# Output projection of the mixer as three rounded float32r products, with operand parts overlaid on ring and arena memory

A Trainium2 kernel in raw Bass, reviewed for correctness before it was run.

## The reference

~~~python
import math
import jax, jax.numpy as jnp
from jax import lax
import numpy as np
D_MODEL = 1024
BATCH = 1
SEQ = 512
DEPTH = 1
HEAD_DIM = 64
SB_HEADS = 8
SB_WIDTH = SB_HEADS * HEAD_DIM
RW_HEADS = 8
RW_WIDTH = RW_HEADS * HEAD_DIM
DECAY_LORA = 64
ICLR_LORA = 64
GATE_LORA = 160
N_BRANCHES = 2
SHIFT_WIDTH = 3 * RW_WIDTH + DECAY_LORA + ICLR_LORA + GATE_LORA
IN_COLS = 3 * SB_WIDTH + SHIFT_WIDTH + N_BRANCHES * D_MODEL
N_GROUPS = 4
EXPERTS_PER_GROUP = 8
N_EXPERTS = N_GROUPS * EXPERTS_PER_GROUP
TOP_K_IN_GROUP = 2
D_EXPERT = 512
Q_BLOCK = 128
NORM_EPS = 1e-6
GN_EPS = 64e-5
L2_EPS = 1e-12
kernel_name = 'hybrid_stickbreak_rwkv7_hmoe_block'
def rmsnorm(x, g):
    xf = x.astype(jnp.float32)
    inv = lax.rsqrt(jnp.mean(xf * xf, axis=-1, keepdims=True) + NORM_EPS)
    return (xf * inv).astype(x.dtype) * g
def stick_breaking_attention(q, k, v):
    seq_len = q.shape[2]
    scale = 1.0 / math.sqrt(q.shape[-1])
    outs = []
    for i in range(seq_len // Q_BLOCK):
        q0 = i * Q_BLOCK
        n_keys = q0 + Q_BLOCK
        qb = q[:, :, q0:n_keys].astype(jnp.float32)
        kb = k[:, :, :n_keys].astype(jnp.float32)
        vb = v[:, :, :n_keys].astype(jnp.float32)
        z = jnp.einsum('bhqd,bhkd->bhqk', qb, kb) * scale
        t_idx = q0 + jnp.arange(Q_BLOCK)[:, None]
        s_idx = jnp.arange(n_keys)[None, :]
        strict = s_idx < t_idx
        log_keep = jnp.where(strict, jax.nn.log_sigmoid(-z), 0.0)
        later = lax.cumsum(log_keep, axis=3, reverse=True) - log_keep
        att = jnp.where(strict, jnp.exp(jax.nn.log_sigmoid(z) + later), 0.0)
        outs.append(jnp.einsum('bhqk,bhkd->bhqd', att, vb).astype(v.dtype))
    return jnp.concatenate(outs, axis=2)
def token_shift(p, mu):
    prev = jnp.pad(p[:, :-1], ((0, 0), (1, 0), (0, 0)))
    return p + mu * (prev - p)
def rwkv7_time_mix(cols, shift_mu, w0, w_decay_up, a0, w_iclr_up, w_gate_up, k_k, k_a, r_k, lnx_w, lnx_b):
    b, s, _ = cols.shape
    xs = token_shift(cols, shift_mu)
    r, k, v, wd, ad, gd = jnp.split(
        xs, [RW_WIDTH, 2 * RW_WIDTH, 3 * RW_WIDTH, 3 * RW_WIDTH + DECAY_LORA,
             3 * RW_WIDTH + DECAY_LORA + ICLR_LORA], axis=-1)
    w = -jax.nn.softplus(-(w0 + jnp.tanh(wd) @ w_decay_up)) - 0.5
    decay = jnp.exp(-jnp.exp(w.astype(jnp.float32)))
    a = jax.nn.sigmoid(a0 + ad @ w_iclr_up)
    g = jax.nn.sigmoid(gd) @ w_gate_up
    kk = k * k_k
    k = k * (1.0 + (a - 1.0) * k_a)
    def heads(t):
        return t.astype(jnp.float32).reshape(b, s, RW_HEADS, HEAD_DIM)
    r_h, k_h, v_h, a_h, kk_h, dec_h = heads(r), heads(k), heads(v), heads(a), heads(kk), heads(decay)
    kk_h = kk_h / jnp.maximum(jnp.sqrt(jnp.sum(kk_h * kk_h, axis=-1, keepdims=True)), L2_EPS)
    vec_a = -kk_h
    vec_b = kk_h * a_h
    def step(state, inp):
        r_t, dec_t, k_t, v_t, a_t, b_t = inp
        sa = jnp.einsum('bhvk,bhk->bhv', state, a_t)
        state = (state * dec_t[:, :, None, :] + sa[..., None] * b_t[:, :, None, :]
                 + v_t[..., None] * k_t[:, :, None, :])
        return state, jnp.einsum('bhvk,bhk->bhv', state, r_t)
    tm = lambda t: jnp.moveaxis(t, 1, 0)
    state0 = jnp.zeros((b, RW_HEADS, HEAD_DIM, HEAD_DIM), jnp.float32)
    _, y = lax.scan(step, state0, (tm(r_h), tm(dec_h), tm(k_h), tm(v_h), tm(vec_a), tm(vec_b)))
    y = jnp.moveaxis(y, 0, 1)
    mean = jnp.mean(y, axis=-1, keepdims=True)
    var = jnp.mean(jnp.square(y - mean), axis=-1, keepdims=True)
    yn = ((y - mean) * lax.rsqrt(var + GN_EPS)).reshape(b, s, RW_WIDTH)
    yn = yn * lnx_w.astype(jnp.float32) + lnx_b.astype(jnp.float32)
    bonus = jnp.sum(r_h * k_h * r_k.astype(jnp.float32), axis=-1, keepdims=True) * v_h
    out = (yn + bonus.reshape(b, s, RW_WIDTH)) * g.astype(jnp.float32)
    return out.astype(cols.dtype)
def hybrid_mixer(h, w_in, gate_bias, shift_mu, w0, w_decay_up, a0, w_iclr_up, w_gate_up,
                 k_k, k_a, r_k, lnx_w, lnx_b, w_o_sb, w_o_rw, w_out):
    b, s, _ = h.shape
    p = h @ w_in
    q, k, v, rw_cols, gate_logits = jnp.split(
        p, [SB_WIDTH, 2 * SB_WIDTH, 3 * SB_WIDTH, 3 * SB_WIDTH + SHIFT_WIDTH], axis=-1)
    to_bhsd = lambda t: t.reshape(b, s, SB_HEADS, HEAD_DIM).transpose(0, 2, 1, 3)
    y_sb = stick_breaking_attention(to_bhsd(q), to_bhsd(k), to_bhsd(v))
    y_sb = y_sb.transpose(0, 2, 1, 3).reshape(b, s, SB_WIDTH)
    y_rw = rwkv7_time_mix(rw_cols, shift_mu, w0, w_decay_up, a0, w_iclr_up, w_gate_up,
                          k_k, k_a, r_k, lnx_w, lnx_b)
    gates = jax.nn.sigmoid(gate_logits + gate_bias)
    g_sb, g_rw = jnp.split(gates, 2, axis=-1)
    merged = g_sb * (y_sb @ w_o_sb) + g_rw * (y_rw @ w_o_rw)
    return merged @ w_out
def hierarchical_moe(h, w_group, w_router, w_up1, w_up3, w_down):
    b, s, d = h.shape
    t = h.reshape(b * s, d)
    n = t.shape[0]
    group_logits = (t @ w_group).astype(jnp.float32)
    group_prob = jax.nn.softmax(group_logits, axis=-1)
    group_sel = jnp.argmax(group_logits, axis=-1)
    group_w = jnp.max(group_prob, axis=-1, keepdims=True)
    expert_logits = (t @ w_router).astype(jnp.float32).reshape(n, N_GROUPS, EXPERTS_PER_GROUP)
    in_group = jnp.einsum('nge,ng->ne', expert_logits, jax.nn.one_hot(group_sel, N_GROUPS, dtype=jnp.float32))
    top_p, top_i = lax.top_k(jax.nn.softmax(in_group, axis=-1), TOP_K_IN_GROUP)
    top_p = top_p / jnp.sum(top_p, axis=-1, keepdims=True)
    expert_ids = group_sel[:, None] * EXPERTS_PER_GROUP + top_i
    combine = jnp.sum(jax.nn.one_hot(expert_ids, N_EXPERTS, dtype=jnp.float32)
                      * (group_w * top_p)[..., None], axis=1).astype(t.dtype)
    y = jnp.zeros_like(t)
    for e in range(N_EXPERTS):
        hid = jax.nn.silu(t @ w_up1[e]) * (t @ w_up3[e])
        y = y + combine[:, e:e + 1] * (hid @ w_down[e])
    return y.reshape(b, s, d)
def setup_inputs(seed: int = 0) -> dict:
    key = jax.random.key(seed)
    ks = jax.random.split(key, 32)
    f32 = jnp.float32
    L = DEPTH
    def nrm(k, shape, scale):
        return jax.random.normal(k, shape, f32) * scale
    return {
        'x': nrm(ks[0], (BATCH, SEQ, D_MODEL), 1.0),
        'c': nrm(ks[1], (BATCH, D_MODEL), 1.0),
        'w_mod': nrm(ks[2], (L, D_MODEL, 6 * D_MODEL), 0.5 * D_MODEL ** -0.5),
        'b_mod': nrm(ks[3], (L, 6 * D_MODEL), 0.01),
        'norm_gains': 1.0 + nrm(ks[4], (L, 4, D_MODEL), 0.02),
        'w_in': nrm(ks[5], (L, D_MODEL, IN_COLS), D_MODEL ** -0.5),
        'gate_bias': nrm(ks[6], (L, N_BRANCHES * D_MODEL), 0.01),
        'shift_mu': jax.random.uniform(ks[7], (L, SHIFT_WIDTH), f32),
        'w0': nrm(ks[8], (L, RW_WIDTH), 0.5),
        'w_decay_up': nrm(ks[9], (L, DECAY_LORA, RW_WIDTH), 0.5 * DECAY_LORA ** -0.5),
        'a0': nrm(ks[10], (L, RW_WIDTH), 0.1),
        'w_iclr_up': nrm(ks[11], (L, ICLR_LORA, RW_WIDTH), ICLR_LORA ** -0.5),
        'w_gate_up': nrm(ks[12], (L, GATE_LORA, RW_WIDTH), GATE_LORA ** -0.5),
        'k_k': 0.85 + nrm(ks[13], (L, RW_WIDTH), 0.05),
        'k_a': 1.0 + nrm(ks[14], (L, RW_WIDTH), 0.05),
        'r_k': nrm(ks[15], (L, RW_HEADS, HEAD_DIM), 0.1),
        'lnx_w': 1.0 + nrm(ks[16], (L, RW_WIDTH), 0.02),
        'lnx_b': nrm(ks[17], (L, RW_WIDTH), 0.01),
        'w_o_sb': nrm(ks[18], (L, SB_WIDTH, D_MODEL), SB_WIDTH ** -0.5),
        'w_o_rw': nrm(ks[19], (L, RW_WIDTH, D_MODEL), RW_WIDTH ** -0.5),
        'w_out': nrm(ks[20], (L, D_MODEL, D_MODEL), D_MODEL ** -0.5),
        'w_group': nrm(ks[21], (L, D_MODEL, N_GROUPS), D_MODEL ** -0.5),
        'w_router': nrm(ks[22], (L, D_MODEL, N_EXPERTS), D_MODEL ** -0.5),
        'w_up1': nrm(ks[23], (L, N_EXPERTS, D_MODEL, D_EXPERT), D_MODEL ** -0.5),
        'w_up3': nrm(ks[24], (L, N_EXPERTS, D_MODEL, D_EXPERT), D_MODEL ** -0.5),
        'w_down': nrm(ks[25], (L, N_EXPERTS, D_EXPERT, D_MODEL), D_EXPERT ** -0.5),
    }
def reference(x, c, w_mod, b_mod, norm_gains, w_in, gate_bias, shift_mu, w0, w_decay_up, a0,
              w_iclr_up, w_gate_up, k_k, k_a, r_k, lnx_w, lnx_b, w_o_sb, w_o_rw, w_out,
              w_group, w_router, w_up1, w_up3, w_down):
    for l in range(DEPTH):
        mod = jax.nn.silu(c) @ w_mod[l] + b_mod[l]
        sh1, sc1, gt1, sh2, sc2, gt2 = [m[:, None, :] for m in jnp.split(mod, 6, axis=-1)]
        h = rmsnorm(x, norm_gains[l, 0]) * (1.0 + sc1) + sh1
        y = hybrid_mixer(h, w_in[l], gate_bias[l], shift_mu[l], w0[l], w_decay_up[l], a0[l],
                         w_iclr_up[l], w_gate_up[l], k_k[l], k_a[l], r_k[l], lnx_w[l], lnx_b[l],
                         w_o_sb[l], w_o_rw[l], w_out[l])
        x = x + gt1 * rmsnorm(y, norm_gains[l, 1])
        h = rmsnorm(x, norm_gains[l, 2]) * (1.0 + sc2) + sh2
        y = hierarchical_moe(h, w_group[l], w_router[l], w_up1[l], w_up3[l], w_down[l])
        x = x + gt2 * rmsnorm(y, norm_gains[l, 3])
    return x
_drawn_inputs = setup_inputs
def setup_inputs(seed=0):
    import zlib
    import numpy as np
    out = dict(_drawn_inputs(seed))
    spreads = {}
    factors = {'gate_bias': 7.372, 'k_k': 4.407, 'lnx_w': 3.122, 'lnx_b': 8.0}
    for name, (base, spread) in spreads.items():
        noise = np.random.default_rng([zlib.crc32(name.encode()), seed]).standard_normal(out[name].shape)
        drawn = base * np.exp(spread * noise) if base else spread * noise
        out[name] = __import__('jax').numpy.asarray(drawn.astype(out[name].dtype))
    for name, factor in factors.items():
        out[name] = (out[name] * factor).astype(out[name].dtype)
    return out
~~~

## The kernel before

This version passed the check below.

Parts that the change does not touch are left out, as marked.

~~~python
from contextlib import ExitStack
import numpy as np
import concourse.bass as bass
from concourse import mybir
F32 = mybir.dt.float32
F32R = mybir.dt.float32r
I32 = mybir.dt.int32
ALU = mybir.AluOpType
ACT = mybir.ActivationFunctionType
AX = mybir.AxisListType.X
P = 128
T = 512
D = 1024
KD = D // P
NT = T // P
W = 512
FT = W // P
HD = 64
NH = 8
C = 64
NCH = T // C
E = 32
EG = 8
NG = 4
CAP = 64
NSET = 3
LOOPED = 30
MAXO = 18
MAXB = LOOPED + MAXO + (E - LOOPED)
NOWHERE = 4096
DECAY = float(np.exp(-0.5))
BIG = 1e30
COL_Q, COL_K, COL_V = 0, W, 2 * W
COL_RW = 3 * W
COL_LORA = COL_RW + 3 * W
N_LORA = 288
COL_GATE = COL_LORA + N_LORA
OFF = [0, 512, 1024, 896]
WID = [T - P * j for j in range(NT)]
ZW = 1280
# ... lines 41 to 43 left out
CONST = {}
# ... lines 45 to 48 left out
NCONST = _at
NEARLY = CONST["ntri"][0]
_rows = [("mu", 15), ("w0", 4), ("a0", 4), ("kk", 4), ("ka", 4), ("rk", 4), ("lnw", 4), ("lnb", 4), ("gb", 16),
         ("bl", 32), ("gl", 24)]
NROW = sum(w for _, w in _rows)
_pw = _rows + [("c", 8), ("bmod", 16), ("g0", 8), ("silc", 8), ("omka", 4), ("A1", 8), ("SH1", 8), ("ss", 16), ("rs", 16),
               ("modc", 32)]
PAR = {}
# ... lines 57 to 60 left out
NPAR = _at
# ... lines 62 to 90 left out
def build(nc, x, c, w_mod, b_mod, gains, w_in, gate_bias, shift_mu, w0, w_decay_up, a0, w_iclr_up, w_gate_up,
# ... lines 92 to 94 left out
    with ctx:
        def sb(name, shape, dt=F32):
            return ctx.enter_context(nc.sbuf_tensor(name, shape, dt))
        def sem(name):
            return ctx.enter_context(nc.semaphore(name))
        h2_dram = nc.dram_tensor("h2_rows", [T, D], F32, kind="Internal").ap()
        mod_dram = nc.dram_tensor("late_rows", [4, D], F32, kind="Internal").ap()
        ye_dram = nc.dram_tensor("choice_rows", [2 * T * 2, D // 2], F32, kind="Internal").ap()
        cst = sb("cst", [P, NCONST])
        par = sb("par", [P, NPAR])
        wr = sb("wr", [P, KD, NG + E])
        with (nc.sbuf_tensor("w_parts", [P, 2, 2, KD, P], F32R) as w_parts,
              nc.sbuf_tensor("between0", [P, 2 * 4096 + 3 * 2048], F32), nc.sbuf_tensor("h_upper", [P, KD, T], F32R) as h_hi,
              nc.sbuf_tensor("between1", [P, 2048], F32), nc.sbuf_tensor("h_lower", [P, KD, T], F32R) as h_lo):
            pass
        ring = sb("ring", [P, 3, 4096])
        with nc.sbuf_tensor("below", [P, 10 * 2048], F32), nc.sbuf_tensor("sp_parts", [P, 4, ZW], F32R) as sp_parts:
            pass
        arena = sb("arena", [P, 17, 2048])
        hT = arena[:, 15:17, :].rearrange("p a (k t) -> p (a k) t", t=T)
        tri_r = sb("tri_r", [P, 2, P], F32R)
        prow = sb("prow", [NROW, P])
        raw = sb("raw", [P, 2, T + 1])
        PC = sb("PC", [P, FT * NCH])
        ST = sb("ST", [P, 2, FT * HD])
        SDZ = sb("SDZ", [P, 2, FT * HD])
        SD, Zs = SDZ[:, 0, :], SDZ[:, 1, :]
        SAs = sb("SAs", [P, 2, FT * HD])
        rt = sb("rt", [P, 2048 // 4])
        routf = sb("routf", [P, 16])
        idx_i = sb("idx_i", [CAP, MAXB], I32)
# ... lines 126 to 129 left out
        ps = ctx.enter_context(nc.psum_tensor("ps", [P, 8, 512], F32))
# ... lines 131 to 154 left out
        AR = S(s_AR, 2).rearrange("p (f c a t) -> p f c a t", f=FT, c=NCH, a=2)
        lora = S(s_lora, 1).rearrange("p (a t) -> p a t", a=4)
        tok = {i: arena[:, i, :].rearrange("p (c f d) -> p c f d", c=NCH, f=FT) for i in (s_Vt, s_Bt, s_Kt, s_H)}
        chk = {i: arena[:, i, :].rearrange("p (f c t) -> p f c t", f=FT, c=NCH)
               for i in (s_MT, s_X, s_XT, s_Mak, s_Mrb, s_Mrk, s_W, s_B, s_Kd)}
        eb = S(s_scr, 3)
        e_buf, l_buf = ([eb[:, ZW * i:ZW * i + ZW] for i in (j, j + 1)] for j in (0, 2))
        sp_lo, sp_hi = ([sp_parts[:, i, :] for i in (j, j + 1)] for j in (0, 2))
        z_of = [psf[:, 1536 * i:1536 * i + ZW] for i in range(2)]
        merged = ring[:, 0, :].rearrange("p (k t) -> p k t", k=KD)
        rows = S(s_rows, 2).rearrange("p (m n) -> p m n", m=4)
        x1 = S(s_x1, 2).rearrange("p (t n) -> p t n", t=NT)
        xin, xn = x1, S(s_rows, 2).rearrange("p (t n) -> p t n", t=NT)
        acc_e = S(5, 1).rearrange("p (b n) -> p b n", b=2)
        silp = rt[:, 0:32 * KD].rearrange("p (k m) -> p k m", k=KD)
        acc_l = [raw[:, 0, 0:512], raw[:, 1, 0:512]] + [a[:, :, :].rearrange("p b n -> p (b n)") for a in (ST, SAs, SDZ)]
        acc_l += [rt[:, :], S(12, 1)[:, 1024:1536], S(12, 1)[:, 1536:2048]]
        y_late = S(2, 1).rearrange("p (t n) -> p t n", t=NT)
        y_early = S(13, 1)[:, 0:1024].rearrange("p (b n) -> p b n", b=2)
        squares = S(12, 1)[:, 1024:2048]
        shift_wr = rt[:, 0:KD * (NG + E)].rearrange("p (k n) -> p k n", k=KD)
        shift_row = rt[:, 470:470 + NG + E]
        h2tok = S(5, 1).rearrange("p (b n) -> p b n", b=2)
        osb = raw[:, :, 1:T + 1]
        gates_rw = ring[:, 2, :].rearrange("p (k t) -> p k t", k=KD)
        gated = S(5, 1)[:, 0:1024].rearrange("p (b n) -> p b n", b=2)
        eset_up = [(ring[:, 0, :], ring[:, 1, :]), (S(8, 2), S(10, 2)), (S(0, 2), S(15, 2))]
        eset_down = [(ring[:, 2, 0:2048], ring[:, 2, 2048:4096]), (S(6, 1), S(7, 1)), (S(2, 1), S(5, 1))]
        hrow = [S(14, 1)[0:CAP, 0:D], S(14, 1)[0:CAP, D:2 * D], S(13, 1)[0:CAP, D:2 * D]]
        hgT = S(12, 1)[:, 0:512].rearrange("p (k s) -> p k s", k=KD)
        yo = S(12, 1)[:, 512:2048].rearrange("p (b n) -> p b n", b=NSET)
        sil, hid, hidT = (S(13, 1)[:, 256 * i:256 * i + 256] for i in range(3))
        def whole(t):
            return ps[:, FIN_BANK[t]:FIN_BANK[t] + 2, :]
        def up_pair(u, k):
            if u == 0:
# ... lines 191 to 252 left out
        UP_BANK, DOWN_BANK = (2, 3, 6), (4, 5, 7)
# ... lines 254 to 256 left out
        FIN_BANK = (6, 2, 0, 4)
        out_stored = sem("out_stored")
        N_SMALL = 4
        FILL_ATT = 2
        LATE_BANK = (2, 3, 4, 5, 2, 3, 2, 3)
        GRAM_FILL = (1, 2)
        GR_PART = 6
        GN_BANK = (0, 1, 6, 7, 4, 5, 0, 1)
        HP_BANK = (0, 1, 6, 7)
# ... lines 266 to 289 left out
        def used_by(n):
# ... lines 291 to 294 left out
            return {"LORA": (w_split, 3), "CK": (w_split, 7), "CR": (w_split, 11), "CV": (w_split, 15), "AQ": (pa_done, 31),
                    "AK": (pa_done, 35), "AV": (pa_done, 39), "GS0": (mix_done, 2), "GS1": (mix_done, 4),
                    "GS2": (mix_done, 6), "GS3": (mix_done, 8), "OSB": (mix_done, 16), "GR0": (mix_done, 18),
                    "GR1": (mix_done, 20), "GR2": (mix_done, 22), "GR3": (mix_done, 24)}[name]
        def arrived(eng, name):
            n = chunk_names.index(name)
            eng.wait_ge(ring_in[slot_of[n]], 16 * slot_of[:n + 1].count(slot_of[n]))
        def ring_place(n):
# ... lines 303 to 305 left out
            return ring[:, :, :].rearrange("p s n -> p (s n)")[:, at:at + chunk_table[n][2]]
        def chunk(name, k):
            return ring_place(chunk_names.index(name)).rearrange("p (k n) -> p k n", k=k)
        up1 = w_up1.rearrange("o e (p k) n -> p (o e) (k n)", k=KD)
        up3 = w_up3.rearrange("o e (p k) n -> p (o e) (k n)", k=KD)
        dn = w_down.rearrange("o e (h p j) n -> p (o e) h (j n)", p=P, j=2)
        esrc = [up1, up3, dn]
        def load_expert(eng, u, m, e):
            if m < 2:
                for i in range(2):
# ... lines 316 to 334 left out
        def _(sp):
            sp.wait_ge(params_in, 16 * N_SMALL)
            for n, (name, src, width, sl) in enumerate(chunk_table):
# ... lines 338 to 354 left out
                    sp.wait_ge(yc_done, NCH)
                    sp.wait_ge(zc_evac, NCH)
                if name == "WO0":
                    sp.wait_ge(sb_gated, KD)
                    sp.wait_ge(rows_moved, 16)
                    for m in range(4):
                        if m in (0, 3):
                            sp.dma_start(rows[:, 0, :] if m == 0 else row_out, mod_dram[m, :].partition_broadcast(P)).then_inc(rows_moved, 16)
                        else:
                            sp.dma_start(V(("SH1", "A1")[m - 1]), mod_dram[m, :].rearrange("(p k) -> p k", k=KD)).then_inc(rows_moved, 16)
                sp.dma_start(ring_place(n).rearrange("p (k n) -> p k n", k=src.shape[1]), src).then_inc(ring_in[sl], 16)
            sp.wait_ge(merged_ready, KD)
            load_expert(sp, 0, 2, 0)
            sp.wait_ge(mix_done, 4 * KD)
            load_expert(sp, 1, 0, 1)
            load_expert(sp, 1, 1, 1)
            sp.wait_ge(y_done, NT)
            load_expert(sp, 1, 2, 1)
            sp.wait_ge(y_done, 2 * NT)
            load_expert(sp, 0, 0, 0)
            load_expert(sp, 0, 1, 0)
            first = lambda i, m: esrc[i][:, bass.ds(2, 1), 2048 * m:2048 * m + 2048].rearrange("p a n -> p (a n)")
            first_down = dn[:, bass.ds(2, 1), :, :].rearrange("p a k n -> p (a k) n")
            sp.wait_ge(x1_ready, 2 * NT)
            for m in range(2):
                sp.dma_start(eset_up[2][0][:, 2048 * m:2048 * m + 2048], first(0, m)).then_inc(w_in_sem[2][m], 16)
            sp.dma_start(eset_down[2][0], first_down[:, 0, :]).then_inc(w_in_sem[2][2], 16)
            sp.wait_ge(logit_done, NT)
            sp.wait_ge(h2_stored, 16 * NT)
            sp.wait_ge(hrow_in[0], 16)
            for m in range(2):
                sp.dma_start(eset_up[2][1][:, 2048 * m:2048 * m + 2048], first(1, m)).then_inc(w_in_sem[2][m], 16)
            sp.dma_start(eset_down[2][1], first_down[:, 1, :]).then_inc(w_in_sem[2][2], 16)
            with sp.Fori(0, LOOPED // NSET - 1) as it:
                for u in range(NSET):
                    sp.wait_ge(up_half, NSET * it + (u + 1))
                    load_expert(sp, u, 0, NSET * it + (NSET + u))
# ... lines 392 to 434 left out
        def _(pool):
            def weight_lower(n):
                name, a, w = proj_tiles[n]
                pool.wait_ge(w_rounded, n + 1)
                nc.gpsimd.tensor_tensor(w_parts[:, n % 2, 1, :, 0:w], chunk(name, KD)[:, :, a:a + w],
                                        w_parts[:, n % 2, 0, :, 0:w].bitcast(F32), ALU.subtract).then_inc(w_split, 1)
            weight_lower(0)
            weight_lower(1)
            for k in range(0, KD, 2):
                pool.wait_ge(h_rounded, k + 1)
                nc.gpsimd.tensor_tensor(h_lo[:, k, :], hT[:, k, :], h_hi[:, k, :].bitcast(F32), ALU.subtract).then_inc(h_split[0], 1)
            for n in range(2, len(proj_tiles)):
                weight_lower(n)
            def diag(buf, ready):
                for j in range(NT):
                    v = buf[:, OFF[j]:OFF[j] + P]
                    last = nc.gpsimd.affine_select(out=v, in_=v, compare_op=ALU.is_gt, fill=0.0, base=0,
                                                   pattern=[[1, P]], channel_multiplier=-1)
                last.then_inc(ready, 1)
            for p in range(NH // 2):
                for i in range(2):
                    pool.wait_ge(sp_ready, 2 * p + i + 1)
                    diag(e_buf[i], sp_masked)
                for i in range(2):
                    pool.wait_ge(att_ready, 2 * p + i + 1)
                    diag(e_buf[i], att_masked)
            pool.wait_ge(gs_ready, 1)
            for n in range(KD):
                pool.wait_ge(osb_evac, n + 1)
                nc.gpsimd.tensor_tensor(merged[:, n, :], merged[:, n, :], osb[:, n % 2, :], ALU.mult).then_inc(sb_gated, 1)
            pool.wait_ge(merged_ready, KD)
            nc.gpsimd.memset(S(14), 0.0)
            nc.gpsimd.memset(S(13)[:, D:2 * D], 0.0).then_inc(hrow_zero, 1)
            pool.wait_ge(merged_ready, KD)
            nc.gpsimd.memset(none, 0.0).then_inc(hrow_zero, 1)
            pool.wait_ge(hrow_zero, 1)
            pool.wait_ge(h2_stored, 16 * NT)
            pool.wait_ge(idx_ready, 1)
            def gather_rows(u, index):
                nc.gpsimd.indirect_dma_start(
                    out=hrow[u], out_offset=None, in_=h2_dram, in_offset=bass.IndirectOffsetOnAxis(ap=index, axis=0),
                    bounds_check=T - 1, oob_is_err=False).then_inc(hrow_in[u], 16)
            def scatter_rows(u, index):
                nc.gpsimd.indirect_dma_start(
                    out=ye_dram, out_offset=bass.IndirectOffsetOnAxis(ap=index, axis=0), in_=yo[:, u, :], in_offset=None,
                    bounds_check=4 * T - 1, oob_is_err=False).then_inc(yo_stored[u], 16)
            for u in range(NSET):
                gather_rows(u, idx_i[:, u:u + 1])
# ... lines 483 to 486 left out
            nc.gpsimd.indirect_dma_start(
                out=ye_dram, out_offset=bass.IndirectOffsetOnAxis(ap=dst_i[:, MAXB - 1:MAXB], axis=0), in_=none, in_offset=None,
                bounds_check=4 * T - 1, oob_is_err=False).then_inc(none_stored, 16)
            with pool.Fori(0, again) as it:
                for u in range(NSET):
                    pool.wait_ge(hg_done, NSET * it + (u + 1))
                    nc.gpsimd.tensor_copy(idx_now[:, u:u + 1], idx_i[:, bass.ds(NSET * it + (NSET + u), 1)]).then_inc(idx_link, 1)
                    pool.wait_ge(idx_link, NSET * it + (u + 1))
                    pool.sem_inc(register_pass, 1)
                    gather_rows(u, idx_now[:, u:u + 1])
                    pool.wait_ge(yo_ready, NSET * it + (u + 1))
                    nc.gpsimd.tensor_copy(dst_now[:, u:u + 1], dst_i[:, bass.ds(NSET * it + u, 1)]).then_inc(dst_link, 1)
                    pool.wait_ge(dst_link, NSET * it + (u + 1))
                    pool.sem_inc(register_pass, 1)
# ... lines 501 to 505 left out
            for u in range(NSET):
                pool.wait_ge(yo_ready, NSET * again + (u + 1))
                nc.gpsimd.tensor_copy(dst_now[:, u:u + 1], dst_i[:, bass.ds(NSET * again + u, 1)]).then_inc(dst_link, 1)
                pool.wait_ge(dst_link, NSET * again + (u + 1))
                pool.sem_inc(register_pass, 1)
# ... lines 511 to 514 left out
            for t in range(NT - 1):
                pool.wait_ge(fin_row, t + 1)
                nc.gpsimd.tensor_tensor(fin[t][:, 1, :], fin[t][:, 1, :], x1[:, t, :], ALU.add).then_inc(first_ready, 1)
        @block.scalar
        def _(act):
# ... lines 520 to 524 left out
            A = nc.scalar.activation
# ... lines 526 to 554 left out
            def weight_upper(n):
                name, a, w = proj_tiles[n]
                arrived(act, name)
                if n >= 2:
                    act.wait_ge(pa_done, n - 1)
                A(w_parts[:, n % 2, 0, :, 0:w], chunk(name, KD)[:, :, a:a + w], ACT.Copy).then_inc(w_rounded, 1)
            weight_upper(0)
            weight_upper(1)
            act.wait_ge(modcol_ready, 1)
            for k in range(KD):
# ... lines 565 to 568 left out
                else:
                    act.wait_ge(xT_odd, k // 2 + 1)
                A(h_hi[:, k, :], hT[:, k, :], ACT.Copy).then_inc(h_rounded, 1)
            g = 0
            def evac(dst, func, **kw):
# ... lines 574 to 611 left out
            for n in range(0, 3 * NCH, 2):
# ... lines 613 to 615 left out
                A(dst[0:64, cc, :, :], src[:, :, 0:64], ACT.Copy)
                A(dst[64:128, cc, :, :], src[:, :, 64:128], ACT.Copy).then_inc(tr_act, 1)
            act.wait_ge(lora_in, 16 * 5)
            A(tri_r[:, 0, :], K("ntri"), ACT.Copy)
            A(tri_r[:, 1, :], K("nones"), ACT.Copy).then_inc(lora_tri, 1)
            nc.scalar.preload_act_table_set("natural_log_exp_and_others")
            def log_term(h):
# ... lines 623 to 629 left out
            def round_term(h):
                act.wait_ge(sp_masked, h + 1)
                A(sp_hi[h % 2], e_buf[h % 2], ACT.Copy).then_inc(sp_rounded, 1)
            def weights_out(h):
                act.wait_ge(cum_done, h + 1)
                A(e_buf[h % 2], z_of[h % 2], ACT.Exp).then_inc(att_ready, 1)
            def gate_out(n):
                act.wait_ge(mix_done, n + 1)
                A(merged[:, n, :], ps[:, 7 - n % 2, :], ACT.Identity, bias=V("gb", n)).then_inc(gs_evac, 1)
            def values_out(p):
                act.wait_ge(av_all, 2 * p + 2)
                A(S4(s_q)[:, p, :], ps[:, 6, :], ACT.Copy).then_inc(ysb_ready, 1)
            for p in range(NH // 2):
                log_term(2 * p)
# ... lines 644 to 653 left out
            act.wait_ge(gs_evac, KD)
            A(merged[:, :, :], merged[:, :, :], ACT.Sigmoid).then_inc(gs_ready, 1)
            def by_parity(a):
                return a.rearrange("p (c h) t -> p h c t", h=2)
            def w_out_of_psum(n):
# ... lines 659 to 663 left out
                A(by_parity(chk[s_W][:, n % FT]), ps[:, 0:2, 0:256].rearrange("p h (c t) -> p h c t", t=C),
                  ACT.Copy).then_inc(invw_evac, 1)
            def swap_halves(f):
                act.wait_ge(gram_evac, 3 * f + 1)
                turned = lambda i, a: by_parity(chk[i][a:a + HD, f])[:, 1 - f % 2]
                A(turned(s_XT, HD), turned(s_W, 0), ACT.Copy)
                A(turned(s_XT, 0), turned(s_W, HD), ACT.Copy).then_inc(invt_swap, 1)
            def output_evac(n):
                act.wait_ge(mix_done, KD + n + 1)
                if n >= 2:
                    act.wait_ge(sb_gated, n - 1)
                A(osb[:, n % 2, :], ps[:, 2 + n % 2, :], ACT.Copy).then_inc(osb_evac, 1)
            swap_halves(0)
            swap_halves(1)
# ... lines 678 to 687 left out
            for b in range(4):
                act.wait_ge(hp_done, 2 * (b // 2) + 2)
                for f0 in range(2):
                    first = 4 * (b // 2) + (b + f0) % 2
                    A(tok[s_H][:, first:first + 3:2, f0::2, :],
                      ps[:, HP_BANK[b], :].rearrange("p (c f d) -> p c f d", c=2, f=FT)[:, :, f0::2, :],
                      ACT.Copy).then_inc(hp_evac, 1)
            act.wait_ge(modc_turned, 1)
            A(shift_row, ps[:, 3, P:P + NG + E], ACT.Copy)
            link(A(prow[0:32, :], ps[0:32, 3, 0:P], ACT.Copy))
            act.dma_start(mod_dram.rearrange("m (f p) -> (m f) p", p=P), prow[0:32, :]).then_inc(rows_moved, 16)
            def gate_evac(n):
                act.wait_ge(mix_done, 2 * KD + n + 1)
                A(gates_rw[:, n, :], ps[:, 2 + n % 2, :], ACT.Sigmoid, bias=V("gb", KD + n)).then_inc(gr_evac, 1)
            for cc in range(NCH):
# ... lines 703 to 705 left out
                A(SAs[:, cc % 2, :].rearrange("p (g b v) -> p g b v", b=2, v=HD),
                  ps[:, 4:6, 256:384].rearrange("p b (g v) -> p g b v", v=HD), ACT.Copy).then_inc(sa_evac, 1)
                act.wait_ge(yc_done, cc + 1)
                for a in (0, HD):
                    A(S4(s_y)[a:a + HD, :, C * cc:C * cc + C],
                      ps[HD - a:2 * HD - a, 7 if cc % 2 else 0, 0:256].rearrange("p (f t) -> p f t", f=FT),
                      ACT.Copy).then_inc(yc_evac, 1)
                for n in range(6):
                    if (KD * n + KD - 1) // GR_PART == cc:
                        gate_evac(n)
            act.dma_start(x1[:, :, :], x.rearrange("o (t p) n -> p (o t) n", p=P)).then_inc(x_in, 16)
            nc.scalar.preload_act_table_set("natural_log_exp_and_others")
            for f in range(FT):
                act.wait_ge(yrw_mean, f + 1)
                A(S4(s_y2)[:, f, :], S4(s_y)[:, f, :], ACT.Square).then_inc(gn_sq, 1)
            for f in range(FT):
                act.wait_ge(gn_sqsum, f + 1)
                link(A(S4(s_y2)[:, f, :], ps[:, GN_BANK[4 + f], :], ACT.Ln, scale=1.0 / HD, bias=eps_gn))
                A(S4(s_y2)[:, f, :], S4(s_y2)[:, f, :], ACT.Exp, scale=-0.5).then_inc(gn_rstd, 1)
            gate_evac(6)
            gate_evac(7)
            nc.scalar.preload_act_table_set("natural_log_exp_and_others")
            for t in range(NT):
                act.wait_ge(y_done, t + 1)
                link(A(squares[:, 0:512], ps[:, t, :], ACT.Square, accum_out=V("ss", t)))
                A(V("ss", t), V("ss", t), ACT.Identity, scale=1.0 / D, bias=eps_rms).then_inc(half_squared, 1)
            for t in range(NT):
                act.wait_ge(y_done, NT + t + 1)
                A(squares[:, 0:512], ps[:, 4 + t, :], ACT.Square, accum_out=V("ss", 4 + t)).then_inc(half_squared, 1)
                act.wait_ge(half_squared, NT + t + 1)
                link(A(V("ss", 4 + t), V("ss", 4 + t), ACT.Ln, scale=1.0 / D, bias=V("ss", t)))
                A(V("rs", 4 + t), V("ss", 4 + t), ACT.Exp, scale=-0.5).then_inc(rstd1, 1)
                act.wait_ge(x1_ready, 2 * t + 2)
                if t == NT - 1:
                    act.wait_ge(x1T_done, NT + 1)
                    A(hT[:, 0:4, P * t:P * t + P], ps[:, 2, :].rearrange("p (k t) -> p k t", k=4), ACT.Copy).then_inc(x1T_evac, 1)
                link(A(squares, x1[:, t, :], ACT.Square, accum_out=V("ss", 8 + t)))
                link(A(V("ss", 8 + t), V("ss", 8 + t), ACT.Ln, scale=1.0 / D, bias=eps_rms))
                A(V("rs", 8 + t), V("ss", 8 + t), ACT.Exp, scale=-0.5).then_inc(rstd2, 1)
                if t < NT - 1:
                    act.wait_ge(x1T_done, t + 1)
                    A(hT[:, :, P * t:P * t + P], psf[:, 1024 * (t % 2):1024 * (t % 2) + D].rearrange("p (k t) -> p k t", k=KD),
                      ACT.Copy).then_inc(x1T_evac, 1)
                act.wait_ge(rstd2, t + 1)
                if t >= 2:
# ... lines 751 to 758 left out
            act.wait_ge(idx_done, 2)
            A(selT, ps[:, 7, :], ACT.Copy).then_inc(selT_ready, 1)
            again = act.value_load(nblk_i[0:1, 20:21], min_val=LOOPED // NSET - 1, max_val=(LOOPED + MAXO) // NSET - 1)
            def silu_out(u, blocks):
                act.wait_ge(up_done, blocks)
                A(sil, ps[:, UP_BANK[u], 0:256], ACT.Silu).then_inc(sil_ready, 1)
            def rows_out(u, blocks, stored):
                act.wait_ge(down_done, blocks)
                if stored is not None:
                    act.wait_ge(yo_stored[u], stored)
                A(yo[:, u, :], ps[:, DOWN_BANK[u], :], ACT.Copy).then_inc(yo_ready, 1)
            for u in range(NSET):
                silu_out(u, u + 1)
# ... lines 772 to 780 left out
            def weigh_first(t):
                act.wait_ge(ring_in[t], 16 * slot_of.count(t) + 32)
                A(fin[t][:, 0, :], fin[t][:, 0, :], ACT.Copy, scale=routf[:, t:t + 1]).then_inc(fin_first, 1)
            def square_sum(t):
                link(A(fin_sq[:, t % 2, :].rearrange("p (h n) -> p h n", h=2), whole(t), ACT.Square, accum_out=V("ss", 12 + t)))
# ... lines 786 to 796 left out
        def _(dve):
# ... lines 798 to 802 left out
            TT, TS, STT, CP = (nc.vector.tensor_tensor, nc.vector.tensor_scalar, nc.vector.scalar_tensor_tensor,
# ... lines 804 to 850 left out
            for k in range(1, KD, 2):
                dve.wait_ge(h_rounded, k + 1)
                TT(h_lo[:, k, :], hT[:, k, :], h_hi[:, k, :].bitcast(F32), ALU.subtract).then_inc(h_split[1], 1)
            dve.wait_ge(par_ready, 1)
            link(TS(V("omka"), V("ka"), -1.0, 1.0, ALU.mult, ALU.add))
# ... lines 856 to 877 left out
            link(ins)
            TT(S(s_sig), S(s_cum), S(s_sig), ALU.subtract).then_inc(cum_ready, 1)
            for f in range(FT):
                dve.wait_ge(pd_done, f + 1)
# ... lines 882 to 920 left out
            for p in range(NH // 2):
# ... lines 922 to 926 left out
                for i in range(2):
                    dve.wait_ge(sp_rounded, 2 * p + i + 1)
                    TT(sp_lo[i], e_buf[i], sp_hi[i].bitcast(F32), ALU.subtract).then_inc(sp_split, 1)
                late_chunk(NH // 2 + p)
            modc = V("modc", 0, 32)
# ... lines 932 to 956 left out
            for f in range(FT):
                BA = psf[:, 0:1024].rearrange("p (c a t) -> p c a t", c=NCH, a=2)
                KA = psf[:, 3072:4096].rearrange("p (c a t) -> p c a t", c=NCH, a=2)
                MM = ps[:, 4 + f % 2, :].rearrange("p (c t) -> p c t", c=NCH)
# ... lines 961 to 1002 left out
                        link(TT(f4(SD[:, :]), f4(ST[:, cc % 2, :]), pc1, ALU.mult))
                        dve.wait_ge(st_done, cc + 1)
                        dve.wait_ge(yc_done, cc)
                        TT(ST[:, (cc + 1) % 2, :], SD[:, :], ps[:, 6, 0:256], ALU.add).then_inc(st_evac, 1)
            for f in range(FT):
                dve.wait_ge(gn_sum, f + 1)
                STT(S4(s_y)[:, f, :], ps[:, GN_BANK[f], :], -1.0 / HD, S4(s_y)[:, f, :], ALU.mult, ALU.add).then_inc(yrw_mean, 1)
            for f in range(FT):
                dve.wait_ge(gn_rstd, f + 1)
                y = S4(s_y)[:, f, :]
                link(TT(y, y, S4(s_y2)[:, f, :], ALU.mult))
                link(STT(y, y, V("lnw", f), S4(s_bonus)[:, f, :], ALU.mult, ALU.add))
                ins = STT(y, y, V("lnb", f), S4(s_g)[:, f, :], ALU.add, ALU.mult)
            ins.then_inc(yrw_ready, 1)
            dve.wait_ge(yrw_ready, 1)
            dve.wait_ge(sb_gated, KD)
            for n in range(KD):
                dve.wait_ge(gr_evac, max(n + 1, 6))
                dve.wait_ge(mix_done, 3 * KD + n + 1)
                link(TT(gated[:, n % 2, :], gates_rw[:, n, :], ps[:, n % 4, :], ALU.mult))
                TT(merged[:, n, :], merged[:, n, :], gated[:, n % 2, :], ALU.add).then_inc(merged_ready, 1)
            dve.wait_ge(rows_moved, 80)
            dve.wait_ge(x_in, 32)
            for t in range(NT):
                dve.wait_ge(half_squared, t + 1)
                TT(y_late[:, t, :], ps[:, t, :], rows[:, 0, 512:1024], ALU.mult)
            logits = rsc[:, 0:NT * (NG + E)].rearrange("p (t n) -> p t n", t=NT)
            gl, el = logits[:, :, 0:NG], logits[:, :, NG:NG + E]
            bc = lambda a, n: a.broadcast_to((P, a.shape[1], n))
            io = K("iota64").rearrange("p (o n) -> p o n", o=1)
            o1 = lambda a: a.rearrange("p (t o) -> p t o", o=1)
            R = rview
            ohg, tmg = R(144, 16, 4), R(160, 16, 4)
            gmax, i_g, m1, m2, i1, i2 = (o1(rt[:, a:a + 4]) for a in (40, 44, 48, 52, 56, 60))
            ml, tme, oh1, oh2, oh = (R(a, 128, 4) for a in (176, 304, 432, 560, 688))
            def logits_out(t):
                dve.wait_ge(logit_done, t + 1)
# ... lines 1040 to 1055 left out
                link(TT(spread(ml), spread(ml), og, ALU.add))
                link(nc.vector.tensor_reduce(of(m1), of(ml), AX, ALU.max))
                first_max(ml, E, m1, oh1, tme, i1)
                link(STT(of(ml), of(oh1), -2 * BIG, of(ml), ALU.mult, ALU.add))
                link(nc.vector.tensor_reduce(of(m2), of(ml), AX, ALU.max))
                first_max(ml, E, m2, oh2, tme, i2)
                link(TT(of(o1(rt[:, 32:36])), of(m2), of(m1), ALU.subtract))
                TT(of(oh), of(oh1), of(oh2), ALU.add).then_inc(oh_ready, 1)
            for t in range(NT):
                if t == NT - 1:
                    dve.wait_ge(rstd2, 2)
                    logits_out(0)
                    link(logits_out(1))
                    choose(0)
                dve.wait_ge(half_squared, NT + t + 1)
                y = y_early[:, t % 2, :]
                link(TT(y, ps[:, 4 + t, :], rows[:, 0, 0:512], ALU.mult))
                dve.wait_ge(rstd1, t + 1)
                STT(x1[:, t, 512:1024], y_late[:, t, :], V("rs", 4 + t), x1[:, t, 512:1024], ALU.mult, ALU.add).then_inc(x1_ready, 1)
                STT(x1[:, t, 0:512], y, V("rs", 4 + t), x1[:, t, 0:512], ALU.mult, ALU.add).then_inc(x1_ready, 1)
            dve.wait_ge(x1T_done, NT)
            CP(hT[:, 4:KD, P * (NT - 1):P * NT], ps[:, 3, :].rearrange("p (k t) -> p k t", k=4)).then_inc(x1T_evac, 1)
            dve.wait_ge(rstd2, NT)
            logits_out(2)
            link(logits_out(3))
            choose(2)
            turn = rt[:, 248:248 + 2 * NT]
            place = rt[:, 200 + 2 * NT * 5:200 + 2 * NT * 6]
            i12 = rt[:, 56:64]
            STT(turn.rearrange("p (c t) -> p c t", c=2), i_g.rearrange("p t o -> p o t").broadcast_to((P, 2, NT)), -float(EG),
                i12.rearrange("p (c t) -> p c t", c=2), ALU.mult, ALU.add)
# ... lines 1087 to 1139 left out
            TS(nblk_i[0:1, 20:21], rt[0:1, 288:289], float(LOOPED // NSET - 1), None, ALU.add).then_inc(route_ready, 1)
            TS(dst_i[:, :], where, 2.0, K("half"), ALU.mult, ALU.add).then_inc(dst_ready, 1)
            dve.wait_ge(gsum_ready, 1)
            gs = o1(rt[:, 64:68])
# ... lines 1144 to 1190 left out
        def _(pe):
# ... lines 1192 to 1255 left out
            for n, (_, _, m_) in enumerate(proj_tiles):
                b = group()
                pe.wait_ge(w_split, n + 1)
                for k in range(KD):
                    if n == 0:
                        pe.wait_ge(h_rounded, k + 1)
                        pe.wait_ge(h_split[k % 2], k // 2 + 1)
                    hi, lo = w_parts[:, n % 2, 0, k, 0:m_], w_parts[:, n % 2, 1, k, 0:m_]
                    mm(ps[0:m_, b, :], hi, h_hi[:, k, :], start=(k == 0), stop=False)
# ... lines 1265 to 1356 left out
            def attention_output(n, ks):
# ... lines 1358 to 1364 left out
                if ks[-1] == FT - 1:
                    last.then_inc(mix_done, 1)
            for p in range(NH // 2):
                scores(p)
# ... lines 1369 to 1481 left out
            for cc in range(NCH):
                cur = ST[:, cc % 2, :]
                def gate_part(at):
                    n, k = divmod(GR_PART * cc + at, KD)
                    gate("GR", n, (k, k + 1), 2 + n % 2)
# ... lines 1487 to 1541 left out
            for f in range(KD):
                if f >= 4:
                    pe.wait_ge(merged_ready, f - 3)
                elif f >= 2:
                    pe.wait_ge(gr_evac, f + 5)
                for k in range(FT):
                    last = mm(ps[:, f % 4, :], orw[k // 2][:, k % 2, P * f:P * f + P], S4(s_y)[:, k, :], start=(k == 0), stop=(k == FT - 1))
                last.then_inc(mix_done, 1)
            def transposes_x1(t):
                if t:
                    pe.wait_ge(x1T_evac, t)
                for half in (1, 0):
                    pe.wait_ge(x1_ready, 2 * t + 2 - half)
                    for k in range(4 * half, 4 * half + 4):
                        last = tr(psf[:, 1024 * (t % 2) + P * k:1024 * (t % 2) + P * k + P], x1[:, t, P * k:P * k + P], ident)
                    if t == NT - 1 or half == 0:
                        last.then_inc(x1T_done, 1)
            def router_logits(t):
                pe.wait_ge(x1T_evac, t + 1 if t < NT - 1 else NT + 1)
                for k in range(KD):
                    last = mm(ps[:, 4 + t, 0:NG + E], hT[:, k, P * t:P * t + P], wr[:, k, :], start=(k == 0),
                              stop=(k == KD - 1), skip_group_check=True)
                last.then_inc(logit_done, 1)
            pe.wait_ge(merged_ready, KD)
            arrived(pe, "WO1")
            for t in range(NT):
                w = chunk("WO1", KD)
                for k in range(KD):
                    last = mm(ps[:, t, :], merged[:, k, P * t:P * t + P], w[:, k, :], start=(k == 0), stop=(k == KD - 1))
                last.then_inc(y_done, 1)
            arrived(pe, "WO0")
            for t in range(NT):
                w = chunk("WO0", KD)
                for k in range(KD):
                    if k == 2 and t >= 2:
                        router_logits(t - 2)
                    if k == 4 and t >= 1:
                        transposes_x1(t - 1)
                    last = mm(ps[:, 4 + t, :], merged[:, k, P * t:P * t + P], w[:, k, :], start=(k == 0), stop=(k == KD - 1))
                last.then_inc(y_done, 1)
            def idle_products(count):
                for _ in range(count):
                    mm(ps[:, 1, :], K("ones"), cst[:, 0:512], start=True, stop=True, skip_group_check=True)
            router_logits(NT - 2)
            transposes_x1(NT - 1)
            idle_products(1)
            router_logits(NT - 1)
            idle_products(4)
            oh = rview(688, 128, 4)
            def ranks(t0):
                pe.wait_ge(oh_ready, t0 // 2 + 1)
                mm(ps[:, 4, E * t0:E * (t0 + 2)], K("before"), oh[:, t0:t0 + 2, :], start=(t0 == 0), stop=False, skip_group_check=True)
                for q in (t0, t0 + 1):
                    last = mm(ps[:, 4, E * (q + 1):E * (NT + 1)].rearrange("p (t e) -> p t e", e=E), K("ones"),
# ... lines 1596 to 1680 left out
_INS = ['x', 'c', 'w_mod', 'b_mod', 'norm_gains', 'w_in', 'gate_bias', 'shift_mu', 'w0', 'w_decay_up', 'a0',
        'w_iclr_up', 'w_gate_up', 'k_k', 'k_a', 'r_k', 'lnx_w', 'lnx_b', 'w_o_sb', 'w_o_rw', 'w_out',
        'w_group', 'w_router', 'w_up1', 'w_up3', 'w_down']
def kernel(**inputs):
# ... lines 1685 to 1688 left out
    for name in _INS:
        a = np.ascontiguousarray(inputs[name])
        arrays[f"in_{name}"] = a
        args.append(nc.dram_tensor(f"in_{name}", a.shape, mybir.dt.from_np(a.dtype), kind="ExternalInput").ap())
    arrays["in_consts"] = constants()
    args.append(nc.dram_tensor("in_consts", (P, NCONST), F32, kind="ExternalInput").ap())
    args.append(nc.dram_tensor("out_0", (1, T, D), F32, kind="ExternalOutput").ap())
# ... lines 1696 to 1699 left out
~~~

## The change

The product of `merged` with `w_out` ran as plain float32 matmuls. The change splits both operands into a float32r upper part and a float32r remainder, and sums upper·upper, lower·upper and upper·lower in PSUM, as the input projection already does. ScalarE rounds the uppers, GpSimd subtracts for the weights and VectorE for `merged`. The upper parts live in arena space that is idle at that time, so `y_early` moves to `SAs`/`SDZ` and one expert load is issued later.

~~~diff
--- before.py
+++ after.py
@@ -106,8 +106,15 @@
         with (nc.sbuf_tensor("w_parts", [P, 2, 2, KD, P], F32R) as w_parts,
               nc.sbuf_tensor("between0", [P, 2 * 4096 + 3 * 2048], F32), nc.sbuf_tensor("h_upper", [P, KD, T], F32R) as h_hi,
               nc.sbuf_tensor("between1", [P, 2048], F32), nc.sbuf_tensor("h_lower", [P, KD, T], F32R) as h_lo):
             pass
+        with (nc.sbuf_tensor("over0", [P, 4096], F32), nc.sbuf_tensor("wo0_lower", [P, KD, 512], F32R) as wo0_lower,
+              nc.sbuf_tensor("over1", [P, 4096 + 1024], F32), nc.sbuf_tensor("m_upper0", [P, 6, 512], F32R) as m_upper0,
+              nc.sbuf_tensor("over2", [P, 7 * 2048], F32), nc.sbuf_tensor("wo0_upper0", [P, 4, 512], F32R) as wo0_upper0,
+              nc.sbuf_tensor("over3", [P, 2048], F32), nc.sbuf_tensor("wo0_upper1", [P, 4, 512], F32R) as wo0_upper1,
+              nc.sbuf_tensor("over4", [P, 2048], F32), nc.sbuf_tensor("m_upper1", [P, 2, 512], F32R) as m_upper1,
+              nc.sbuf_tensor("over5", [P, 3072], F32), nc.sbuf_tensor("wo1_upper", [P, KD, 512], F32R) as wo1_upper):
+            pass
         ring = sb("ring", [P, 3, 4096])
         with nc.sbuf_tensor("below", [P, 10 * 2048], F32), nc.sbuf_tensor("sp_parts", [P, 4, ZW], F32R) as sp_parts:
             pass
         arena = sb("arena", [P, 17, 2048])
@@ -169,10 +176,15 @@
         silp = rt[:, 0:32 * KD].rearrange("p (k m) -> p k m", k=KD)
         acc_l = [raw[:, 0, 0:512], raw[:, 1, 0:512]] + [a[:, :, :].rearrange("p b n -> p (b n)") for a in (ST, SAs, SDZ)]
         acc_l += [rt[:, :], S(12, 1)[:, 1024:1536], S(12, 1)[:, 1536:2048]]
         y_late = S(2, 1).rearrange("p (t n) -> p t n", t=NT)
-        y_early = S(13, 1)[:, 0:1024].rearrange("p (b n) -> p b n", b=2)
+        y_early = [a[:, :, :].rearrange("p b n -> p (b n)") for a in (SAs, SDZ)]
         squares = S(12, 1)[:, 1024:2048]
+        m_hi = [m_upper0[:, k, :] for k in range(6)] + [m_upper1[:, k, :] for k in range(2)]
+        m_lo = [w_parts[:, :, :, :, :].rearrange("p a b k n -> p (a b k n)")[:, 512 * k:512 * k + 512] for k in range(KD)]
+        wo_hi = [[wo1_upper[:, k, :] for k in range(KD)],
+                 [wo0_upper0[:, k, :] for k in range(4)] + [wo0_upper1[:, k, :] for k in range(4)]]
+        wo_lo = [[h_lo[:, k, :] for k in range(KD)], [wo0_lower[:, k, :] for k in range(KD)]]
         shift_wr = rt[:, 0:KD * (NG + E)].rearrange("p (k n) -> p k n", k=KD)
         shift_row = rt[:, 470:470 + NG + E]
         h2tok = S(5, 1).rearrange("p (b n) -> p b n", b=2)
         osb = raw[:, :, 1:T + 1]
@@ -366,14 +378,14 @@
             sp.wait_ge(merged_ready, KD)
             load_expert(sp, 0, 2, 0)
             sp.wait_ge(mix_done, 4 * KD)
             load_expert(sp, 1, 0, 1)
-            load_expert(sp, 1, 1, 1)
             sp.wait_ge(y_done, NT)
             load_expert(sp, 1, 2, 1)
             sp.wait_ge(y_done, 2 * NT)
             load_expert(sp, 0, 0, 0)
             load_expert(sp, 0, 1, 0)
+            load_expert(sp, 1, 1, 1)
             first = lambda i, m: esrc[i][:, bass.ds(2, 1), 2048 * m:2048 * m + 2048].rearrange("p a n -> p (a n)")
             first_down = dn[:, bass.ds(2, 1), :, :].rearrange("p a k n -> p (a k) n")
             sp.wait_ge(x1_ready, 2 * NT)
             for m in range(2):
@@ -461,8 +473,15 @@
             pool.wait_ge(gs_ready, 1)
             for n in range(KD):
                 pool.wait_ge(osb_evac, n + 1)
                 nc.gpsimd.tensor_tensor(merged[:, n, :], merged[:, n, :], osb[:, n % 2, :], ALU.mult).then_inc(sb_gated, 1)
+            def output_weight_lower(half, k):
+                pool.wait_ge(w_rounded, len(proj_tiles) + KD * half + k + 1)
+                nc.gpsimd.tensor_tensor(wo_lo[half][k], chunk(("WO1", "WO0")[half], KD)[:, k, :], wo_hi[half][k].bitcast(F32), ALU.subtract).then_inc(w_split, 1)
+            for k in range(KD):
+                output_weight_lower(0, k)
+            for k in range(KD):
+                output_weight_lower(1, k)
             pool.wait_ge(merged_ready, KD)
             nc.gpsimd.memset(S(14), 0.0)
             nc.gpsimd.memset(S(13)[:, D:2 * D], 0.0).then_inc(hrow_zero, 1)
             pool.wait_ge(merged_ready, KD)
@@ -724,8 +743,20 @@
                 A(S4(s_y2)[:, f, :], S4(s_y2)[:, f, :], ACT.Exp, scale=-0.5).then_inc(gn_rstd, 1)
             gate_evac(6)
             gate_evac(7)
             nc.scalar.preload_act_table_set("natural_log_exp_and_others")
+            def output_weight_upper(half, k):
+                A(wo_hi[half][k], chunk(("WO1", "WO0")[half], KD)[:, k, :], ACT.Copy).then_inc(w_rounded, 1)
+            arrived(act, "WO1")
+            for k in range(KD):
+                output_weight_upper(0, k)
+                act.wait_ge(merged_ready, k + 1)
+                A(m_hi[k], merged[:, k, :], ACT.Copy).then_inc(h_rounded, 1)
+            arrived(act, "WO0")
+            for k in range(KD):
+                if k == 4:
+                    act.wait_ge(mix_done, 4 * KD)
+                output_weight_upper(1, k)
             for t in range(NT):
                 act.wait_ge(y_done, t + 1)
                 link(A(squares[:, 0:512], ps[:, t, :], ACT.Square, accum_out=V("ss", t)))
                 A(V("ss", t), V("ss", t), ACT.Identity, scale=1.0 / D, bias=eps_rms).then_inc(half_squared, 1)
@@ -1014,14 +1045,20 @@
                 link(STT(y, y, V("lnw", f), S4(s_bonus)[:, f, :], ALU.mult, ALU.add))
                 ins = STT(y, y, V("lnb", f), S4(s_g)[:, f, :], ALU.add, ALU.mult)
             ins.then_inc(yrw_ready, 1)
             dve.wait_ge(yrw_ready, 1)
+            def merged_lower(k):
+                dve.wait_ge(h_rounded, KD + k + 1)
+                TT(m_lo[k], merged[:, k, :], m_hi[k].bitcast(F32), ALU.subtract).then_inc(h_split[1], 1)
             dve.wait_ge(sb_gated, KD)
             for n in range(KD):
                 dve.wait_ge(gr_evac, max(n + 1, 6))
                 dve.wait_ge(mix_done, 3 * KD + n + 1)
                 link(TT(gated[:, n % 2, :], gates_rw[:, n, :], ps[:, n % 4, :], ALU.mult))
                 TT(merged[:, n, :], merged[:, n, :], gated[:, n % 2, :], ALU.add).then_inc(merged_ready, 1)
+                if n:
+                    merged_lower(n - 1)
+            merged_lower(KD - 1)
             dve.wait_ge(rows_moved, 80)
             dve.wait_ge(x_in, 32)
             for t in range(NT):
                 dve.wait_ge(half_squared, t + 1)
@@ -1067,9 +1104,9 @@
                     logits_out(0)
                     link(logits_out(1))
                     choose(0)
                 dve.wait_ge(half_squared, NT + t + 1)
-                y = y_early[:, t % 2, :]
+                y = y_early[t % 2]
                 link(TT(y, ps[:, 4 + t, :], rows[:, 0, 0:512], ALU.mult))
                 dve.wait_ge(rstd1, t + 1)
                 STT(x1[:, t, 512:1024], y_late[:, t, :], V("rs", 4 + t), x1[:, t, 512:1024], ALU.mult, ALU.add).then_inc(x1_ready, 1)
                 STT(x1[:, t, 0:512], y, V("rs", 4 + t), x1[:, t, 0:512], ALU.mult, ALU.add).then_inc(x1_ready, 1)
@@ -1561,24 +1598,28 @@
                 for k in range(KD):
                     last = mm(ps[:, 4 + t, 0:NG + E], hT[:, k, P * t:P * t + P], wr[:, k, :], start=(k == 0),
                               stop=(k == KD - 1), skip_group_check=True)
                 last.then_inc(logit_done, 1)
-            pe.wait_ge(merged_ready, KD)
-            arrived(pe, "WO1")
+            def output_products(half, t, k):
+                if t == 0:
+                    pe.wait_ge(h_split[1], KD // 2 + k + 1)
+                    pe.wait_ge(w_split, len(proj_tiles) + KD * half + k + 1)
+                at, bank = slice(P * t, P * t + P), 4 * half + t
+                mm(ps[:, bank, :], m_hi[k][:, at], wo_hi[half][k], start=(k == 0), stop=False)
+                mm(ps[:, bank, :], m_lo[k][:, at], wo_hi[half][k], start=False, stop=False)
+                return mm(ps[:, bank, :], m_hi[k][:, at], wo_lo[half][k], start=False, stop=(k == KD - 1))
             for t in range(NT):
-                w = chunk("WO1", KD)
+                pe.wait_ge(merged_ready, KD // 2 + t + 1)
                 for k in range(KD):
-                    last = mm(ps[:, t, :], merged[:, k, P * t:P * t + P], w[:, k, :], start=(k == 0), stop=(k == KD - 1))
+                    last = output_products(0, t, k)
                 last.then_inc(y_done, 1)
-            arrived(pe, "WO0")
             for t in range(NT):
-                w = chunk("WO0", KD)
                 for k in range(KD):
                     if k == 2 and t >= 2:
                         router_logits(t - 2)
                     if k == 4 and t >= 1:
                         transposes_x1(t - 1)
-                    last = mm(ps[:, 4 + t, :], merged[:, k, P * t:P * t + P], w[:, k, :], start=(k == 0), stop=(k == KD - 1))
+                    last = output_products(1, t, k)
                 last.then_inc(y_done, 1)
             def idle_products(count):
                 for _ in range(count):
                     mm(ps[:, 1, :], K("ones"), cst[:, 0:512], start=True, stop=True, skip_group_check=True)
~~~

## The check

The check is the build for the chip, then a run in the instruction-level simulator with its race detector on. The run must end, and the outputs must be finite and agree with the reference within bounds. The ways it can end:

A. it passes
B. a data race: two accesses to the same memory (SBUF, PSUM or DRAM) that nothing orders, a PSUM bank conflict among them
C. a semaphore race: a wait that different increments can meet, or an increment or clear that is not ordered with a wait and can change what the wait sees
D. deadlock or hang: instructions wait on each other for ever, whether the build finds the cycle, the simulator stops, or the run times out
E. NaN or inf turns up in an output or on the way
F. wrong values: finite, but they differ from the reference by more than the check allows
G. a read of memory that was never written or still holds another tile's data, or an access out of bounds
H. the build refuses the kernel: no space, an operand or instruction that the hardware rules do not allow, or a check of the builder such as low-precision accumulation
I. the chip stops the program with an error

## The review, before the run

**Addresses.** Offsets are in words from the ring start. The ring is 12288 words, so arena slot i starts at 12288+2048i.
- `wo0_lower` is at 4096, which is ring slot 1.
- `m_upper0` is 13312–16384: the upper half of slot 0 and all of slot 1.
- `wo0_upper0` is at 30720, slot 9. `wo0_upper1` is slot 11.
- `m_upper1` is `S(13)[:, 0:1024]`. `wo1_upper` is slots 15–16.
- `m_lo` is `w_parts`, which is ring slot 0, so `merged` is reduced in place. `h_lo` is slots 6–7.

**Expert loads against the new buffers (most suspicious at first).**
- `load_expert(sp, 1, 0, 1)` still runs after `mix_done` 4·KD, and `eset_up[1]` is `(S(8,2), S(10,2))`. If m named a matrix, this would overwrite slot 9.
- The code for set 2 writes half `m` of each matrix under `w_in_sem[2][m]`, and the loop reloads m=0 after `up_half`. So m names a half: m=0 fills slots 8 and 10, and m=1 fills 9 and 11.
- The m=1 load is the one moved behind `y_done` 2·NT. Safe.
- Slots 6–7 reload after `y_done` NT, when the half-0 lowers are finished.
- Ring slots 0 and 1 reload after `y_done` 2·NT. Ring slot 2 holds no new part. Slots 0–1 reload after `x1_ready` 2·NT.

**Other overlays.**
- `rows[:, 0, :]` appears to be slot 0 words 0–1023. The 4096+1024 pad skips exactly those.
- Slots 15–16 (`hT`): ScalarE has waited `mix_done` 3·KD in `gate_evac(7)`, so the gate products are finished. `hT` is refilled only after the x1 transposes, which PE issues after half 0.
- Slots 9 and 11 are written after `merged_ready` KD, which implies `mix_done` 4·KD.
- The pool memset covers `S(13)[:, D:2 * D]`, disjoint from `m_upper1`.

**In-place chains.**
- VectorE adds, `merged_ready` lets ScalarE round, `h_rounded` lets VectorE subtract, `h_split[1]` lets PE read.
- For weights: DMA, `arrived(act, …)`, `w_rounded`, pool subtract, `w_split`, PE. Every reader is ordered.

**Counts.**
- `w_rounded` and `w_split` start from `len(proj_tiles)` and gain KD per half. The waits are `len + KD*half + k + 1`.
- `h_rounded` starts at 8 and goes to 16. `h_split[1]` starts at 4 and goes to 12; PE waits `KD // 2 + k + 1`.
- In the code shown, each has one incrementing engine.

**Deadlock.**
- ORW product f≥4 needs `merged_ready` f−3. VectorE now also needs ScalarE's rounding, which needs WO1.
- The visible chunk waits reach at most `mix_done` 24 plus the end of the scan, so WO1 does not depend on ORW.
- `merged_lower(n-1)` trails by one merge, so VectorE and ScalarE do not wait on each other in a cycle.

**PSUM.** Bank t was last read for ORW n=t+4, and `merged_ready` 5+t covers that read. Each group has one start and one stop. Banks 4–7, the transposes and the router keep their order.

**y_early.** `SAs` and `SDZ` are 512 words each, idle after the scan in the code shown. VectorE's first write follows `half_squared` NT+1, hence `y_done`, hence the scan's PE reads.

**Numerics and build.** Only lower·lower is dropped, as in the input projection. Both operands are float32r, the output fits one bank, and writers use float32r views. Copy needs no table change.

**Least trust.** Two points rest on lines not shown. One is the previous tenant of slot 13, because `m_hi[6]` is written after `merged_ready` 7, possibly before ORW f=7 ends. The explicit `mix_done` waits around slots 8–11 suggest that `s_y` and part of `orw` live there instead. The other is that `none`, zeroed by the pool in this window, is not in `SAs` or `SDZ`.

Chances: A 80%, B 8%, C 2%, D 3%, E 1%, F 3%, G 1%, H 2%, I 0%.

Forecast: A

## The result

The version passed the check. It also gave the right result on a Trainium2 chip.

## An earlier try

An earlier version of this change failed with a data race:

~~~text
PsumBankConflict: PSUM bank conflict (core 0): PE WRITE(ps) and the earlier DVE READ(ps) both use PSUM bank 0, partitions 0-31, and nothing orders them: the earlier instruction is DVE instruction #378 and engine PE is only synchronized with DVE instructions through #376. Two engines may not access one 2048-byte PSUM bank within the same 32-partition quadrant at the same time, reads included and whether or not their bytes overlap (here partitions 0-127 on DVE and 0-127 on PE): the bank is one single-ported RAM per partition and the hardware does not arbitrate. On trn2 the NEFF runs to completion and NRT reports TRAINIUM_NC_ERROR_TYPE_PSUM_COLLISION (NRT_EXEC_COMPLETED_WITH_ERR, code 1004), a colliding read can return corrupted data and a colliding Activation or DVE write is mostly dropped; measured for every pairing of a PE write, an Activation read or write and a DVE read or write in one block, clean across quadrants and across banks. Order the two with a semaphore wait, or put them on different banks. (neuron-cc's scheduler fences such pairs, in a pass concourse does not run; Tile serializes the accesses to each PSUM bank.)
[cut]
~~~

From that version to this one:

~~~diff
--- before.py
+++ after.py
@@ -1602,18 +1602,19 @@
             def output_products(half, t, k):
                 if t == 0:
                     pe.wait_ge(h_split[1], KD // 2 + k + 1)
                     pe.wait_ge(w_split, len(proj_tiles) + KD * half + k + 1)
                 at, bank = slice(P * t, P * t + P), 4 * half + t
                 mm(ps[:, bank, :], m_hi[k][:, at], wo_hi[half][k], start=(k == 0), stop=False)
                 mm(ps[:, bank, :], m_lo[k][:, at], wo_hi[half][k], start=False, stop=False)
                 return mm(ps[:, bank, :], m_hi[k][:, at], wo_lo[half][k], start=False, stop=(k == KD - 1))
             for t in range(NT):
+                pe.wait_ge(merged_ready, KD // 2 + t + 1)
                 for k in range(KD):
                     last = output_products(0, t, k)
                 last.then_inc(y_done, 1)
             for t in range(NT):
                 for k in range(KD):
                     if k == 2 and t >= 2:
                         router_logits(t - 2)
                     if k == 4 and t >= 1:
                         transposes_x1(t - 1)
~~~

## Which parts matter

Each of these was run through the same check:

- the change without its part at lines 376 to 465 (from `first = lambda i, m: esrc[i][:, bass.ds(2, 1), 2048 * m:2048 * m + 204`) of the kernel before: deadlocked ("DeadlockException: Deadlock detected! / simulate(): machine quiescent with 29 timeline(s) still parked — deadlock: /   core 0 I-1335: parked on DeviceAcquire { device: Engine { engine: Activation, component: WAIT_STAGE }, role: OTHER, parts: DeviceParts { mask: 65535, mode: 0 } }")
- the change without its part at lines 1565 to 1580 (from `pe.wait_ge(merged_ready, KD)`) of the kernel before: failed with a data race ("RaceCondition: Single-core race (core 0) / READ(arena) without proper synchronization with prior op WRITE(h_lower) which is Pool instruction #97, but this READ is only synchronized with Pool instructions through #96. / Prior Instruction I-557 :  PL TensorTensor wait:S[w_rounded]>=16 out=[dt.float32r@h_lower_set:[[4096, 128], [1, 512]]] in=[dt.float32@arena_set+12288:[[34816, 128], [1, 512]], dt.float32@wo1_upper_set:[[4096, 128], [1, 512]]] op=AluOpType.subtract  update:S[w_split]++1")

## Why

**PSUM banks 0–3; the earlier try failed at bank 0.** VectorE reads `ps[:, n % 4, :]` for merge n, and half 0 of the new product writes `ps[:, t, :]`. Bank 0 is last read at n=4.

The first product waits for `h_split[1]` at `KD // 2 + k + 1` = 5. That is `merged_lower(0)`, which VectorE issues right after merge 1. PE also has the wait of its last `w_o_rw` product (f=7), `merged_ready` 4, which is the add of merge 3. Neither covers merge 4.

The tool text fits this count. If each call is one VectorE instruction, after the add of merge 3 come `merged_lower(2)` and then the bank-0 read of merge 4. That is a step of two, as from #376 to #378.

`pe.wait_ge(merged_ready, KD // 2 + t + 1)` asks for 5 at t=0, so the add of merge 4 is done and its read with it. By counting, the same line at t=1 to 3 adds nothing. The t=0 trips already wait up to `h_split[1]` 12, behind every merge. Keeping only the t=0 wait was not run.

**Weights reduced in place.** The second run with a part left out shows `h_lower` as output and `arena_set+12288` as input of the same subtract. Word 12288 of the arena is slot 6, where `h_lo` also begins, so `wo_lo[0]` overwrites the chunk it is computed from. Its `w_rounded` wait of 16 gives 15 projection tiles.

With the old PE part, the plain products' `chunk("WO1", KD)` names those bytes. `merged_ready` and the chunk's arrival do not order PE after the Pool subtract. The text does not name the reading engine, but the plain product fits. In this version PE waits for `w_split` at `len(proj_tiles) + KD * half + k + 1`. Pool waited for `w_rounded` first, so the upper part is covered too.

**`merged` reduced in place.** `m_lo[k]` and `merged[:, k, :]` both start at ring word 512k. ScalarE rounds after `merged_ready` k+1, VectorE subtracts after `h_rounded` KD+k+1, and PE waits for `h_split[1]`. Dropping any of these three waits could let a value be overwritten or read too early; not run.

**The Pool part.** The run without lines 376 to 465 deadlocked. The diff changes two things there: the later `load_expert(sp, 1, 1, 1)` and the Pool subtracts. In code order Pool's subtracts come first, then PE's `w_split` wait, then PE's `y_done` increment; ScalarE's `act.wait_ge(y_done, t + 1)` follows its rounding. Without the subtracts PE waits for a `w_split` value nothing supplies, and ScalarE waits for PE. The message names only a ScalarE instruction, so it does not separate this from the missing load.

**Expert load.** Half 1 of set 1 fills slots 9 and 11, which hold `wo_hi[1]`. It now follows `y_done` 2·NT. Left behind `mix_done` 4·KD, it could write there while ScalarE rounds or PE reads. Not run by itself.

**`y_early`.** The old place, `S(13)[:, 0:1024]`, is now `m_hi[6]` and `m_hi[7]`. VectorE writes at t=0 after `half_squared` NT+1, while PE still needs those parts for later t of half 1. `SAs` and `SDZ` are 512 words each and idle by then in the code shown. Keeping the old place was not run.

**Numerics.** Of the four partial products only lower·lower is dropped, and each bank's group of this product has one `start` and one `stop`. The check and the chip run passed.

**Not settled.** No run isolates the moved load, `y_early`, or the ScalarE `mix_done` wait at k == 4, which looks already implied by `merged_ready` KD. The earlier users of slots 9, 11 and 13 are partly in lines left out.

## On a chip

The version did give the right result on a Trainium2 chip, as stated with the result. That does not prove the ordering by itself: the PSUM page of the Trainium skill says the hardware neither arbitrates nor stalls on a bank collision, and that reads near the edge of the overlap can be wrong without the error being raised. So the ordering rests on the waits in the code and the race detector.

## The review in hindsight

The forecast was right. The deciding step was in the PSUM paragraph: "Bank t was last read for ORW n=t+4, and `merged_ready` 5+t covers that read." The earlier try failed for want of exactly that line, so the review closed the place that mattered with the right number.

It did not say that the `h_split[1]` waits alone would not have covered the bank, nor that the wait is needed only at t=0. Both follow from `if n: merged_lower(n - 1)` and from PE's waits at t=0 up to 12.

The least trust went to the former tenant of slot 13 and to `none`. No run shows trouble at either, and part of the code that would settle them is left out. The handling of slots 9 and 11, by reading m as a half rather than a matrix, was sound and agrees with the pass.

## What to carry to other kernels

When a consumer's wait on "all inputs merged" is replaced by finer waits on each operand part, check again what else the old wait ordered. Here it also kept PE's writes off PSUM banks that VectorE was still reading, and operand semaphores need not cover the last read of the output bank. When a lower part is written over its own source, check every reader of those bytes: one that needs the original must be finished before the write, and one that comes later must be ordered after the write, as PE is here by waiting for the writer's semaphore. The run with the old PE part showed a read that nothing ordered with the write.
